# A change to a kernel

A Trainium2 kernel in raw Bass. Each change is traced through the code before it is run; then its result is given, and at the end why.

## The inputs

From the reference program:

~~~python
D_MODEL = 1024
BATCH = 1
SEQ = 512
DEPTH = 1
CHUNK = 64
EPS = 1e-6
GMLP_BLOCK = 128
GMLP_GROUPS = 4
GMLP_GROUP_DIM = 128
GMLP_WIDTH = GMLP_GROUPS * GMLP_GROUP_DIM
HG_HEADS = 8
HG_DK = 128
HG_DV = D_MODEL // HG_HEADS
HG_WIDTH = HG_HEADS * HG_DK
HG_VWIDTH = HG_HEADS * HG_DV
N_BRANCH = 2
D_FF = 4 * D_MODEL
IN_SPLITS = (GMLP_WIDTH, GMLP_WIDTH, HG_WIDTH, HG_WIDTH, HG_VWIDTH, HG_VWIDTH, D_MODEL, D_MODEL)
IN_COLS = sum(IN_SPLITS)
DEPTH_2 = 2
N_EVEN = (DEPTH_2 + 1) // 2
N_ODD = DEPTH_2 // 2
D_FF_2 = 2816
N_MOD = 9
ATT_HEADS = 4
ATT_QK_DIM = 64
ATT_V_DIM = 2 * ATT_QK_DIM
QK_COLS = ATT_HEADS * 2 * ATT_QK_DIM
ATT_WIDTH = ATT_HEADS * ATT_V_DIM
Q_BLOCK = 128
POOL_WINDOWS = (2, 4, 8, 16)
POOL_GROUPS = len(POOL_WINDOWS)
POOL_WIDTH = D_MODEL // 2
POOL_GROUP_DIM = POOL_WIDTH // POOL_GROUPS
AB_IN_WIDTH = 2 * QK_COLS + ATT_WIDTH + POOL_WIDTH
MIX_WIDTH = ATT_WIDTH + POOL_WIDTH
CONV_WIDTH = D_MODEL
CONV_K = 3
_drawn_inputs = setup_inputs
def setup_inputs(seed=0):
    out = dict(first_inputs(seed))
    for name, value in second_inputs(seed + 1).items():
        if name != "x":
            out[name + "_2"] = value
    return out
def setup_inputs(seed=0):
    import zlib
    import numpy as np
    out = dict(_drawn_inputs(seed))
    spreads = {}
    factors = {'gmlp_ln_g': 2.988,
     'gmlp_ln_b': 7.623,
     'hg_norm_g': 2.676,
     'qk_norm_g_2': 8.0,
     'lambda_q1_2': 64.0,
     'lambda_k1_2': 200.0,
     'lambda_q2_2': 4.299,
     'lambda_k2_2': 2.82,
     'subln_g_2': 2.913}
    for name, (base, spread) in spreads.items():
        noise = np.random.default_rng([zlib.crc32(name.encode()), seed]).standard_normal(out[name].shape)
        drawn = base * np.exp(spread * noise) if base else spread * noise
        out[name] = __import__('jax').numpy.asarray(drawn.astype(out[name].dtype))
    for name, factor in factors.items():
        out[name] = (out[name] * factor).astype(out[name].dtype)
    return out
~~~

## The kernel

This version passes the check below. Parts that the changes do not touch are left out, as marked.

~~~python
from contextlib import ExitStack
import concourse.bass as bass
from concourse import mybir
F32 = mybir.dt.float32
F32R = mybir.dt.float32r
I32 = mybir.dt.int32
U8 = mybir.dt.uint8
ALU = mybir.AluOpType
ACT = mybir.ActivationFunctionType
AX = mybir.AxisListType
ds = bass.ds
P = 128
EPS = 1e-6
class Steps:
    def __init__(self, sem, names, reps=1, base=0):
        self.sem, self.names, self.base, self.per = sem, list(names), base, len(names)
        assert len(set(self.names)) == self.per
        self.end = base + reps * self.per
        self.place = {n: k for k, n in enumerate(self.names)}
        self.cursor = 0
    def one(self, name):
        assert self.names[self.cursor % self.per] == name, (name, self.names[self.cursor % self.per])
        self.cursor += 1
        return 1
    def after(self, name, i=0):
        k = self.base + self.place[name] + 1
        return k + i * self.per if isinstance(i, int) else i * self.per + k
    def before(self, i=0):
        return self.base + i * self.per if isinstance(i, int) else i * self.per + self.base
# ... lines 30 to 37 left out
):
    _, S, D = x.shape
    DK = D // P
    NT = S // P
    PAN = 2 * P
    UNIT = DK * PAN
    GW = gmlp_ln_g.shape[1]
    FF = w_ff1.shape[2]
# ... lines 46 to 51 stand in the diff
    AQ = w_ada_2.shape[2] // FFG
    AC = AQ // P
    LAM_INIT = 0.8 - 0.6 * 1.0
    WIN = (2, 4, 8, 16)
    ZU, ZV = 0, GW
    ZQ, ZF, ZI, ZO, GA, GB = (2 * GW + k * D for k in range(6))
    U_HG = 0
    U_GM = U_HG + 4 * PAIRS
    U_MIX = U_GM + 4
    U_OUT = U_MIX + 4 * PAIRS
    U_FF = U_OUT + 4
# ... lines 63 to 83 left out
    with ctx:
        cursor = [(nc.sbuf_usable_end - nc.sbuf_bytes_remaining + 31) // 32 * 32]
        def sb(name, shape, dt, offset=None):
# ... lines 87 to 93 left out
        def sem(name):
            return ctx.enter_context(nc.semaphore(name))
        xT = sb("xT", [P, DK, S], F32)
        w_raw = sb("w_raw", [P, 2, UNIT], F32)
        w_hi = sb("w_hi", [P, 2, UNIT], F32R)
        w_lo = sb("w_lo", [P, 2, UNIT], F32R)
        a_hi = sb("a_hi", [P, DK, S], F32R)
        a_lo = sb("a_lo", [P, DK, S], F32R)
# ... lines 102 to 104 left out
        sq = sb("sq", [P, 2, S], F32)
        stats = sb("stats", [P, 2, S], F32)
        ssq, rstd = stats[:, 0, :], stats[:, 1, :]
# ... lines 108 to 110 left out
        ones = sb("ones", [P, P], F32)
        half_ones = sb("half_ones", [P, P], F32)
        ident = sb("ident", [P, P], F32)
        causal = sb("causal", [P, P], F32)
        cols = sb("cols", [P, 112], F32)
        mod = sb("mod", [P, 2, MODS], F32)
        b_cols = sb("b_cols", [P, 2, MODS], F32)
# ... lines 118 to 121 left out
        eps_col = sb("eps_col", [P, 1], F32)
# ... lines 123 to 131 left out
        def ar(name, shape, dt, kb):
            return sb(name, shape, dt, arena + kb * KB)
# ... lines 134 to 139 left out
        x_in = ar("x_in", [P, NT, D], F32, 0)
        vec_rows = ar("vec_rows", [P, P], F32, 16)
        b_rows = ar("b_rows", [MODS, 2, P], F32, 17)
        xor_i = ar("xor_i", [P, P], I32, 20)
# ... lines 144 to 149 stand in the diff
        zo = ar("zo", [P, 2 * S], F32, 44)
        st = ar("st", [P, 2 * NT, P], F32, 48)
        zi = ar("zi", [P, NT, PAN], F32, 52)
# ... lines 153 to 187 left out
        po = ctx.enter_context(nc.psum_tensor("po", [P, 2, 2, S], F32))
        pm = ctx.enter_context(nc.psum_tensor("pm", [P, 4, S], F32))
        raw_landed = [sem("raw_landed0"), sem("raw_landed1")]
        hi_done = sem("weight_hi_act")
# ... lines 192 to 198 stand in the diff
        ada_landed = [sem("ada_landed0"), sem("ada_landed1")]
        gm_landed = sem("gm_landed")
        at_landed = sem("at_landed")
# ... lines 202 to 207 stand in the diff
        s_r_act, s_r_dve = sem("gates_act"), sem("gates_dve")
        s_h_act, s_h_dve, s_h_pe = sem("hg_act"), sem("hg_dve"), sem("hg_pe")
# ... lines 210 to 214 left out
        s_win = sem("windows_pool")
        s_w_act, s_w_dve = sem("ffn_act"), sem("ffn_dve")
# ... lines 217 to 224 stand in the diff
                hid[:, 0:S], hid[:, S:2 * S]]
        TAIL = ["ffn", "01", "02", "10", "11", "12"]
        H = [slice(0, S // 2), slice(S // 2, S)]
        tail_pe, tail_dve = Steps(s_tail_pe, TAIL), Steps(s_tail_dve, TAIL)
# ... lines 229 to 234 stand in the diff
                names += [f"hi{k}b" for k in range(DK)]
                norm_act[name] = Steps(s_n_act, names, base=ba)
                ba = norm_act[name].end
                names = [f"add{k}" for k in range(DK - 1)] + [f"t{k}{half}" for half in "ab" for k in range(DK)]
                names += [f"lo{k}" for k in range(DK)]
                norm_dve[name] = Steps(s_n_dve, names, base=bd)
                bd = norm_dve[name].end
                norm_pe[name] = Steps(s_n_pe, ["suma", "sumb"], base=bp)
                bp = norm_pe[name].end
# ... lines 244 to 247 left out
            ba = norm_act[name].end
# ... lines 249 to 253 left out
            bd = norm_dve[name].end
            norm_pe[name] = Steps(s_n_pe, ["sum"] + (["plain_sum"] if name == "00" else []), base=bp)
            bp = norm_pe[name].end
# ... lines 257 to 288 left out
        ba, bd = 0, 1
        for l in range(2):
            for j in range(2):
                for g, n in enumerate(GROUPS):
                    ffn_act[l, j, g] = Steps(s_w_act, ["hi"], reps=n // 2, base=ba)
                    ffn_dve[l, j, g] = Steps(s_w_dve, ["lo"], reps=n // 2, base=bd)
                    ba, bd = ffn_act[l, j, g].end, ffn_dve[l, j, g].end
# ... lines 296 to 340 left out
        cv_act = Steps(s_c_act, ["hi"], reps=PAIRS)
# ... lines 342 to 345 left out
        C_MIX, C_FFN, C_FINAL, C_NG, C_CONV, C_PS, C_C, C_SUB, C_HG, C_QG = 0, 8, 16, 24, 72, 96, 100, 108, 109, 110
# ... lines 347 to 355 left out
        x_unit = {"ffn": U_OUT, "00": U_FF + 8 * FFG - 4,
                  "01": U_FFN[0, 0, len(GROUPS) - 1] + GROUPS[-1], "02": U_ABO,
                  "10": U_FFN[0, 1, len(GROUPS) - 1] + GROUPS[-1],
                  "11": U_FFN[1, 0, len(GROUPS) - 1] + GROUPS[-1], "12": U_CO}
        def taken(eng, un, banks=2):
# ... lines 361 to 390 stand in the diff
                kc = src.shape[1]
                dst = w_raw[:, slot, 0:kc * PAN].rearrange("p (k n) -> p k n", k=kc)
                sp.dma_start(dst, src).then_inc(raw_landed[slot], 16)
# ... lines 394 to 401 stand in the diff
            for k, o in enumerate((ZU, ZU + PAN, ZV, ZV + PAN)):
                load(k % 2, 2 * (U_GM + k) - 2, win[:, :, o:o + PAN])
            wua, wub = view(w_up_a[0]), view(w_up_b[0])
            with sp.Fori(1, PAIRS + 1) as i:
                for k, (w, o) in enumerate(((win, GB), (wub, 0), (win, GA), (wua, 0))):
                    load(k % 2, at(i, 8, 2 * (U_MIX + k - 4) - 2), w[:, :, ds(i * PAN + (o - PAN), PAN)])
            def square(w, u0, n=4):
                v = view(w)
                with sp.Fori(0, n // 2) as i:
                    for k in range(2):
                        load(k, at(i, 4, 2 * (u0 + k) - 2), v[:, :, ds(i * 2 * PAN + k * PAN, PAN)])
# ... lines 413 to 434 left out
            def load_heads(slot, un, h):
                sp.wait_ge(lo_done, 2 * un - 2)
                dst = w_raw[:, slot, :].rearrange("p (k two n) -> p k two n", k=DK, two=2)
# ... lines 438 to 457 left out
            for t in range(NT):
                sp.wait_ge(s_o_dve, out_dve.after(f"c{t}"))
                sp.dma_start(out[0, t * P:(t + 1) * P, :], ev[:, t % 2, :]).then_inc(stored[t % 2], 16)
            for s in range(2):
                sp.wait_ge(stored[s], 8 * NT)
        @block.gpsimd
        def _(pool):
            pool.memset(ones[:, :], 1.0).then_inc(consts_ready, 1)
            pool.memset(half_ones[:, :], 0.0).then_inc(consts_ready, 1)
            pool.memset(ident[:, :], 0.0).then_inc(consts_ready, 1)
# ... lines 468 to 477 left out
            pool.iota(xor_i[:, :], pattern=[[0, P]], base=0, channel_multiplier=1).then_inc(consts_ready, 1)
            pool.iota(col_i[:, :], pattern=[[1, P]], base=0, channel_multiplier=0).then_inc(consts_ready, 1)
            pool.iota(dif_i[:, :], pattern=[[1, P]], base=0, channel_multiplier=-1).then_inc(consts_ready, 1)
            pool.memset(zero8[:, :], 0.0).then_inc(consts_ready, 1)
# ... lines 482 to 487 stand in the diff
                    pool.wait_ge(chunk_done, 2 * U_OUT)
                elif o >= 2:
# ... lines 490 to 495 left out
            for g, w in enumerate(WIN):
                src = pu[:, g, :]
                sh = 1
                for m in range(w.bit_length() - 1):
                    dst = hid[:, (m % 2) * S:(m % 2 + 1) * S]
# ... lines 501 to 506 left out
                    pool.tensor_copy(dst[:, 0:sh], src[:, 0:sh]).then_inc(s_win, win_pool.one(f"pb{g}{m}"))
                    src, sh = dst, sh * 2
# ... lines 509 to 517 left out
        def _(pe):
            def product(slot, un, kc, hi, lo, wait_k=None, ks=None, between=None, wait_hi=None):
# ... lines 520 to 559 left out
            def product_tokens(slot, un, wait_k=None, between=None):
# ... lines 561 to 563 left out
                for t in range(NT):
                    if between is not None and t == NT // 2:
                        between()
                    for k in range(DK):
                        if wait_k is not None and t == 0:
                            wait_k(k)
                        if t == 0 and k == DK // 2:
                            pe.wait_ge(lo_done, at(un, 2, 2))
# ... lines 572 to 578 left out
            def product_tail(slot, un, kc, hi, lo, name, wait_k=None):
                pe.wait_ge(lo_done, 2 * un + 1)
                pe.wait_ge(out_taken[slot], un + 2 - slot)
                for b, cols_ in ((0, slice(0, S)), (1, H[0]), (1, H[1])):
                    for k in range(kc):
                        if b == 0 and wait_k is not None:
                            wait_k(k)
                        if b == 0 and k == DK // 2:
                            pe.wait_ge(lo_done, 2 * un + 2)
# ... lines 588 to 593 left out
                        if cols_ is H[1] and k == kc // 2 - 1:
                            pe.wait_ge(norm_dve[name].sem, norm_dve[name].after(f"add{DK - 2}"))
                            pe.matmul(pm[:, 0, H[0]], ones[:, :], ssq[:, H[0]], start=True, stop=False)
                            pe.wait_ge(s_n_act, norm_act[name].after("sq7a"))
                            pe.matmul(pm[:, 0, H[0]], ones[:, :], sq[:, 1, H[0]], start=False, stop=True)\
                                .then_inc(s_n_pe, norm_pe[name].one("suma"))
                    if cols_ is H[0]:
                        mm.then_inc(s_tail_pe, tail_pe.one(name))
                    else:
# ... lines 603 to 619 stand in the diff
                def low_rows(ks):
                    for k in ks:
                        pe.wait_ge(norm_dve[name].sem, norm_dve[name].after(f"lo{k}"))
                        for b in range(2):
                            c = slice(k * PAN + b * P, k * PAN + (b + 1) * P)
                            mm = pe.matmul(po[:, 0, b, :], w_hi[:, 0, c], a_lo[:, k, :],
                                           start=False, stop=(k == DK - 1))
                            if k == DK - 1:
# ... lines 628 to 633 stand in the diff
                    for b in range(2):
                        c = slice(k * PAN + b * P, k * PAN + (b + 1) * P)
                        pe.matmul(po[:, 1, b, :], w_hi[:, 1, c], a_hi[:, k, :], start=(k == 0), stop=False)
# ... lines 637 to 641 left out
                pe.wait_ge(lo_done, 2 * un + 4)
# ... lines 643 to 647 left out
            def norm_sum(name):
                pe.wait_ge(norm_dve[name].sem, norm_dve[name].after(f"add{DK - 3}"))
                pe.matmul(pm[:, 0, :], ones[:, :], ssq[:, :], start=True, stop=False)
                for k in (DK - 2, DK - 1):
                    pe.wait_ge(s_n_act, norm_act[name].after(f"sq{k}"))
                    gains = sum_gain[:, k - (DK - 2), :] if name == "00" else ones[:, :]
                    mm = pe.matmul(pm[:, 0, :], gains, sq[:, k % 2, :], start=False, stop=(k == DK - 1))
                mm.then_inc(s_n_pe, norm_pe[name].one("sum"))
                if name == "00":
                    pe.wait_ge(s_fin_dve, fin_dve.after(f"p{DK - 1}"))
                    pe.matmul(pm[:, 1, :], ones[:, :], plain_ssq, start=True, stop=True)\
                        .then_inc(s_n_pe, norm_pe[name].one("plain_sum"))
            def normed(name):
                return lambda k: pe.wait_ge(norm_dve[name].sem, norm_dve[name].after(f"lo{k}"))
# ... lines 662 to 684 stand in the diff
                    pe.wait_ge(out_taken[slot], at(un, 1, 2 - slot))
                if tokens:
                    o = po[:, slot, :, :].rearrange("p b (t n) -> p (b t) n", n=PAN)
                    t = j // 4
                    for k in range(2 * (j % 4), 2 * (j % 4) + 2):
                        ah, al = a_hi[:, k, t * P:(t + 1) * P], a_lo[:, k, t * P:(t + 1) * P]
# ... lines 691 to 694 left out
                else:
                    b, k = divmod(j, DK)
                    wh = w_hi[:, slot, k * PAN + b * P:k * PAN + (b + 1) * P]
                    wl = w_lo[:, slot, k * PAN + b * P:k * PAN + (b + 1) * P]
                    o = po[:, slot, b, :]
                    pe.matmul(o, wh, a_hi[:, k, :], start=(k == 0), stop=False)
                    pe.matmul(o, wh, a_lo[:, k, :], start=False, stop=False)
# ... lines 702 to 710 stand in the diff
                def ahead(j0, j1):
                    for j in range(j0, j1):
# ... lines 713 to 733 left out
                for h in range(2):
                    for j in range(NT - 1):
                        n = (NT - 1 - j) * P
                        o = (0, 384, 640)[j]
                        dst = pm[:, 2 * h + (j > 0), (0, 0, 256)[j]:(0, 0, 256)[j] + n]
# ... lines 739 to 743 left out
                for h in range(2):
                    for i in range(NT):
                        dst = pm[:, h, i * P:(i + 1) * P]
# ... lines 747 to 1002 left out
        def _(act):
            def done(un):
                act.wait_ge(chunk_done, at(un, 2, 2))
            def weight_hi(un, halves=(0, 1), s=0):
                for h in halves:
                    part = slice(h * UNIT // 2, (h + 1) * UNIT // 2)
                    if h == 0:
                        act.wait_ge(raw_landed[s], at(un - s, 8, 16))
                        if not (isinstance(un, int) and un < 2):
                            act.wait_ge(chunk_done, at(un, 2, -2))
                    act.activation(w_hi[:, s, part], w_raw[:, s, part], ACT.Copy).then_inc(hi_done, 1)
            def log_exp_table():
                act.preload_act_table_set("natural_log_exp_and_others")
            def norm_halves(name, u0):
                na, nd = norm_act[name], norm_dve[name]
                log_exp_table()
                shift = norm_cols(name)[1]
                def square(k, cols_, step):
                    act.activation(sq[:, k % 2, cols_], xT[:, k, cols_], ACT.Square).then_inc(s_n_act, na.one(step))
                def log(half):
                    act.wait_ge(s_n_pe, norm_pe[name].after(f"sum{half}"))
                    c = H["ab".index(half)]
                    act.activation(rstd[:, c], pm[:, "ab".index(half), c], ACT.Ln, bias=eps_col[:, :], scale=1.0 / D)\
                        .then_inc(s_n_act, na.one(f"ln{half}"))
                def root(half):
                    act.wait_ge(s_n_act, na.after(f"ln{half}"))
                    c = H["ab".index(half)]
                    act.activation(rstd[:, c], rstd[:, c], ACT.Exp, scale=-0.5).then_inc(s_n_act, na.one(f"rstd{half}"))
                def hi(k, half):
                    act.wait_ge(nd.sem, nd.after(f"t{k}{half}"))
                    c = H["ab".index(half)]
                    act.activation(a_hi[:, k, c], rows[k][:, c], ACT.Identity, bias=shift[:, k:k + 1])\
                        .then_inc(s_n_act, na.one(f"hi{k}{half}"))
# ... lines 1036 to 1043 left out
                act.wait_ge(nd.sem, nd.after(f"add{DK - 3}"))
# ... lines 1045 to 1061 left out
            def norm(name, u0=None):
                if name in TAIL:
                    norm_halves(name, u0)
                    return
                na, nd = norm_act[name], norm_dve[name]
                log_exp_table()
                for k in range(DK):
                    if u0 is not None and k in (0, 2, 4):
                        weight_hi(u0 + 2 + k // 2, s=(k // 2) % 2)
                    wait_x(act, name, k)
                    if k >= 2:
                        act.wait_ge(nd.sem, nd.after(f"add{k - 2}"))
# ... lines 1074 to 1081 stand in the diff
                    .then_inc(s_n_act, na.one("ln"))
                act.wait_ge(s_n_act, na.after("ln"))
                act.activation(rstd[:, :], rstd[:, :], ACT.Exp, scale=-0.5).then_inc(s_n_act, na.one("rstd"))
                shift = norm_cols(name)[1]
                for k in range(DK):
                    act.wait_ge(nd.sem, nd.after(f"t{k}"))
# ... lines 1088 to 1096 stand in the diff
                    act.activation(plain_rstd, pm[:, 1, :], ACT.Ln, bias=eps_col[:, :], scale=1.0 / D)\
                        .then_inc(s_n_act, na.one("plain_ln"))
# ... lines 1099 to 1109 stand in the diff
                s = m % 2
                done(p * 4 + (U_HG + m))
                if m == 3:
                    act.activation(zi[:, :, :], po[:, s, :, :].rearrange("p b (t n) -> p (b t) n", n=PAN), ACT.Copy)\
# ... lines 1114 to 1117 left out
            def gate_step(p, step):
                if step == "e":
                    act.wait_ge(s_r_dve, fr_dve.after("a", p))
                    act.activation(ev[:, 1, :], ev[:, 1, :], ACT.Exp).then_inc(s_r_act, fr_act.one("e"))
# ... lines 1122 to 1137 left out
                elif step == "k":
                    act.wait_ge(s_r_dve, fr_dve.after("t", p))
                    act.activation(kk[:, :], ev[:, 0, :], ACT.Exp).then_inc(s_r_act, fr_act.one("k"))
# ... lines 1141 to 1171 left out
            def pair(p, more):
# ... lines 1173 to 1201 left out
                for h in range(2):
                    for j in range(NT - 1):
                        for i in range(j + 1, NT):
                            o = (0, 384, 640)[j] + (i - 1 - j) * P
                            src = cum[:, h * S + i * P:h * S + (i + 1) * P]
                            dst = eq[:, h, o:o + P]
# ... lines 1208 to 1372 left out
            def exps(n):
# ... lines 1374 to 1376 left out
                for r in range(2):
                    act.activation(pr[:, n % 2, r, 0:N], pm[:, r, 0:N], ACT.Exp,
                                   bias=small[:, 8 + 2 * (n % 2) + r:9 + 2 * (n % 2) + r],
# ... lines 1380 to 1458 left out
        def _(dve):
            def done(un):
                dve.wait_ge(chunk_done, at(un, 2, 2))
            def weight_lo(un, halves=(0, 1), s=0):
                for h in halves:
                    part = slice(h * UNIT // 2, (h + 1) * UNIT // 2)
                    dve.wait_ge(hi_done, at(un, 2, h + 1))
                    dve.tensor_tensor(w_lo[:, s, part], w_raw[:, s, part], w_hi[:, s, part].bitcast(F32),
                                      ALU.subtract).then_inc(lo_done, 1)
            def add_squares(name, chunks):
                na, nd = norm_act[name], norm_dve[name]
                for k in chunks:
                    dve.wait_ge(s_n_act, na.after(f"sq{k}"))
                    if k:
                        dve.wait_ge(nd.sem, nd.after(f"add{k - 1}"))
                    if name == "00" and k == 0:
                        ins = dve.tensor_scalar(ssq[:, :], sq[:, 0, :], square_gain[:, 0:1], None, ALU.mult)
                    elif name == "00":
                        ins = dve.scalar_tensor_tensor(ssq[:, :], sq[:, k % 2, :], square_gain[:, k:k + 1], ssq[:, :],
                                                       ALU.mult, ALU.add)
                    elif k == 0:
                        ins = dve.tensor_copy(ssq[:, :], sq[:, 0, :])
                    else:
                        ins = dve.tensor_tensor(ssq[:, :], ssq[:, :], sq[:, k % 2, :], ALU.add)
                    ins.then_inc(nd.sem, nd.one(f"add{k}"))
                    if name == "00":
                        add_plain(k)
# ... lines 1486 to 1493 left out
            def norm_halves(name, u0, rest):
                na, nd = norm_act[name], norm_dve[name]
                gain, shift = norm_cols(name)
                def t(k, half):
                    c = H["ab".index(half)]
                    dve.scalar_tensor_tensor(rows[k][:, c], xT[:, k, c], gain[:, k:k + 1], rstd[:, c],
                                             ALU.mult, ALU.mult).then_inc(nd.sem, nd.one(f"t{k}{half}"))
# ... lines 1501 to 1506 left out
                dve.wait_ge(s_n_act, na.after("rstdb"))
                for k in range(DK):
                    t(k, "b")
                for k in range(DK):
                    dve.wait_ge(s_n_act, na.after(f"hi{k}b"))
                    dve.scalar_tensor_tensor(a_lo[:, k, :], rows[k], shift[:, k:k + 1], a_hi[:, k, :].bitcast(F32),
                                             ALU.add, ALU.subtract).then_inc(nd.sem, nd.one(f"lo{k}"))
                weight_lo(u0 + 5, s=1)
            def norm(name, u0=None):
                na, nd = norm_act[name], norm_dve[name]
                gain, shift = norm_cols(name)
                if name == "00":
                    add_plain(DK - 2)
                    add_plain(DK - 1)
                dve.wait_ge(s_n_act, na.after("rstd"))
                def t(k):
                    if k >= 2:
                        dve.wait_ge(nd.sem, nd.after(f"lo{k - 2}"))
                    dve.scalar_tensor_tensor(nt[:, k % 2, :], xT[:, k, :], gain[:, k:k + 1], rstd[:, :],
                                             ALU.mult, ALU.mult).then_inc(nd.sem, nd.one(f"t{k}"))
                def lo(k):
                    dve.wait_ge(s_n_act, na.after(f"hi{k}"))
                    dve.scalar_tensor_tensor(a_lo[:, k, :], nt[:, k % 2, :], shift[:, k:k + 1],
                                             a_hi[:, k, :].bitcast(F32), ALU.add, ALU.subtract)\
                        .then_inc(nd.sem, nd.one(f"lo{k}"))
                t(0)
                for k in range(1, DK):
                    t(k)
                    lo(k - 1)
# ... lines 1536 to 1544 stand in the diff
                    if then is not None and v:
                        add_squares(then, (2 * v - 2, 2 * v - 1))
                    s = (u0 + v) % 2
                    dve.wait_ge(out_taken[s], u0 + v - s + 2)
                    def gated(b, cols_=slice(0, S), s=s, v=v):
# ... lines 1550 to 1557 left out
                    if v == 3 and then in TAIL:
                        dve.wait_ge(s_tail_pe, tail_pe.after(then))
                        gated(1, H[0]).then_inc(s_tail_dve, tail_dve.one(then))
                        add_squares(then, (DK - 2,))
                        def rest():
                            dve.wait_ge(chunk_done, 2 * (u0 + 3) + 2)
                            gated(1, H[1]).then_inc(out_taken[s], 1)
# ... lines 1565 to 1568 left out
                    if v < 2 or (more and (v == 2 or then is None)):
                        weight_lo(u0 + v + 2, s=s)
                    if beside is not None:
                        beside(v)
            for s in (s_h_dve, s_m_dve, s_f_dve, s_w_dve):
                dve.sem_inc(s, 1)
# ... lines 1575 to 1585 stand in the diff
            dve.reciprocal(c_act[:, :], c_act[:, :]).then_inc(s_pre_dve, pre_dve.one("c2"))
# ... lines 1587 to 1601 stand in the diff
            dve.wait_ge(masks_ready, 2)
            for v in range(LV):
                h = HALVES[v]
# ... lines 1605 to 1613 left out
            def decay(p, step):
                if step == "a":
                    dve.wait_ge(out_taken[0], p * 4 + (U_HG + 4))
# ... lines 1617 to 1639 left out
            def exponents(v, semaphore, steps):
                h = HALVES[v]
                c3, d3 = halves(cum[:, :], h), halves(de[:, v % 2, :], h)
# ... lines 1643 to 1648 left out
            def pair(p, more):
# ... lines 1650 to 1653 left out
                def keep(v):
                    if v == LV:
                        kept, mask, got = st[:, :, :], level_mask[:, v, :].unsqueeze(1), level_scores(v)
                        shape = [P, 2 * NT, P]
                    else:
# ... lines 1659 to 1662 left out
                        shape = [P, 2 * NT, P // (2 * h), h]
# ... lines 1664 to 1699 left out
                for h in range(2):
                    if h:
                        scores_there(LV - 1)
                    c3 = cum[:, h * S:h * S + 384].rearrange("p (t n) -> p t n", n=P)
# ... lines 1704 to 1776 left out
            def branches(i, first=False):
                u0 = i * 4 + U_MIX
                for v in range(2):
# ... lines 1780 to 1782 left out
                    dst = hid[:, :] if v == 0 else ev[:, 1, :]
# ... lines 1784 to 2154 left out
    for i, (shape, dtype) in enumerate(_OUTS):
# ... lines 2156 to 2161 left out
~~~

## The check

Each version is built for the chip and then run in the instruction-level simulator with its race detector on. The run must end, and the outputs must be finite and agree with the reference within bounds. A version can fail by a data race, a semaphore race, a deadlock, NaN or inf, wrong values, a read of memory that it has not written, or a refusal by the build. The simulator fills memory that was never written with NaN and refuses most reads of bytes that still belong to an earlier tile.

## Change 1, to the kernel above

~~~diff
--- before.py
+++ after.py
@@ -46,6 +46,7 @@
     FFG = FF // D
     FF2 = ffn_wg_2.shape[3]
     PAIRS = D // PAN
+    QUADS = DK // 2
     HALVES = [64, 32, 16, 8, 4, 2, 1]
     LV = len(HALVES)
     MODS = w_ada_2.shape[2] // P
@@ -144,6 +145,7 @@
         col_i = ar("col_i", [P, P], I32, 21)
         dif_i = ar("dif_i", [P, P], I32, 22)
         gt_f = ar("gt_f", [P, P], F32, 23)
+        sq_mix = ar("sq_mix", [P, 2, QUADS, S], F32, 32)
         cum = ar("cum", [P, 2 * S], F32, 32)
         kk = ar("kk", [P, 2 * S], F32, 36)
         qq = ar("qq", [P, 2 * S], F32, 40)
@@ -192,7 +194,8 @@
         lo_done = sem("weight_lo_dve")
         chunk_done = sem("chunk_done")
         out_taken = [sem("out_taken0"), sem("out_taken1")]
-        x_landed = sem("x_landed")
+        x_landed = [sem("x_landed0"), sem("x_landed1")]
+        first_landed = sem("first_landed")
         vec_landed = sem("vec_landed")
         consts_ready = sem("consts_ready")
         masks_ready = sem("masks_ready")
@@ -202,6 +205,7 @@
         query_landed = [sem("query_landed0"), sem("query_landed1")]
         stored = [sem("stored0"), sem("stored1")]
         s_pre_pe, s_pre_dve, s_pre_act = sem("pre_pe"), sem("pre_dve"), sem("pre_act")
+        s_pre_pool = sem("pre_pool")
         s_n_act, s_n_dve, s_n_pe = sem("norm_act"), sem("norm_dve"), sem("norm_pe")
         s_fin_dve = sem("final_norm_dve")
         s_tail_pe, s_tail_dve = sem("tail_half_pe"), sem("tail_half_dve")
@@ -217,8 +221,11 @@
         s_a_act, s_a_dve, s_a_pe = sem("at_act"), sem("at_dve"), sem("at_pe")
         s_c_act, s_c_dve = sem("cv_act"), sem("cv_dve")
         s_o_pe, s_o_dve = sem("out_pe"), sem("out_dve")
-        pre_pe = Steps(s_pre_pe, ["vec", "b0", "b1"] + [f"x{k}" for k in range(DK)])
-        pre_dve = Steps(s_pre_dve, ["zero", "vec", "b0", "b1", "c1", "c2", "c3"] + [f"x{k}" for k in range(DK)])
+        pre_pe = Steps(s_pre_pe, [f"x{j}a" for j in range(QUADS)] + [f"x{j}b" for j in range(QUADS - 1)]
+                       + ["vec", f"x{QUADS - 1}b", "b0", "b1"])
+        pre_dve = Steps(s_pre_dve, ["zero"] + [f"x{j}a" for j in range(QUADS)] + [f"x{j}b" for j in range(QUADS - 1)]
+                        + ["vec", f"x{QUADS - 1}b", "b0", "b1", "c1", "c2", "c3"])
+        pre_pool = Steps(s_pre_pool, [f"add{j}{half}" for half in "ab" for j in (0, 2)])
         pre_act = Steps(s_pre_act, ["ec"])
         NORMS = ["mix", "ffn", "00", "01", "02", "10", "11", "12"]
         rows = [nt[:, 0, :], nt[:, 1, :], ev[:, 0, 0:S], ev[:, 0, S:2 * S], ev[:, 1, 0:S], ev[:, 1, S:2 * S],
@@ -229,6 +236,18 @@
         norm_act, norm_dve, norm_pe = {}, {}, {}
         ba = bd = bp = 0
         for name in NORMS:
+            if name == "mix":
+                names = ["sq0a", "sq1a", "sq2a", "sq3a", "sq0b", "sq1b", "lna", "rstda", "sq2b", "sq3b"]
+                names += ["hi0a", "hi1a", "hi2a", "hi3a", "lnb", "hi4a", "rstdb", "hi5a", "hi6a", "hi7a"]
+                names += [f"hi{k}b" for k in range(DK)]
+                norm_act[name] = Steps(s_n_act, names, base=ba)
+                ba = norm_act[name].end
+                names = [f"t{k}{half}" for half in "ab" for k in range(DK)] + [f"lo{k}" for k in range(DK)]
+                norm_dve[name] = Steps(s_n_dve, names, base=bd)
+                bd = norm_dve[name].end
+                norm_pe[name] = Steps(s_n_pe, ["suma", "sumb"], base=bp)
+                bp = norm_pe[name].end
+                continue
             if name in TAIL:
                 names = [f"sq{k}" for k in range(DK - 1)] + ["sq7a", "lna", "rstda", "hi0a", "hi1a", "sq7b"]
                 names += ["hi2a", "hi3a", "lnb", "hi4a", "rstdb", "hi5a", "hi6a", "hi7a"]
@@ -361,30 +380,14 @@
             s = un % 2
             eng.wait_ge(out_taken[s], un - s + 2 + banks)
         def wait_x(eng, name, k):
-            if name == "mix":
-                eng.wait_ge(s_pre_dve, pre_dve.after(f"x{k}"))
-            else:
-                taken(eng, x_unit[name] + k // 2, k % 2 + 1)
+            taken(eng, x_unit[name] + k // 2, k % 2 + 1)
         block = ctx.enter_context(nc.Block())
         @block.sync
         def _(sp):
-            sp.dma_start(x_in[:, :, :], x[0].rearrange("(t p) d -> p t d", p=P)).then_inc(x_landed, 16)
-            rows = [
-                (0, norm_mix.rearrange("a (k p) -> (a k) p", p=P)),
-                (8, norm_ffn.rearrange("a (k p) -> (a k) p", p=P)),
-                (16, final_norm.rearrange("(k p) -> k p", p=P)),
-                (24, norm_g_2.rearrange("l j (k p) -> (l j k) p", p=P)),
-                (72, conv_w_2.rearrange("a j (k p) -> (a j k) p", p=P)),
-                (96, pool_scale_2.rearrange("a (k p) -> (a k) p", p=P)),
-                (100, c_2.rearrange("a (k p) -> (a k) p", p=P)),
-                (108, subln_g_2),
-                (109, hg_norm_g),
-            ]
-            for at_row, src in rows:
-                sp.dma_start(vec_rows[at_row:at_row + src.shape[0], :], src).then_inc(vec_landed, 16)
             for h in range(2):
-                sp.dma_start(vec_rows[110:112, 64 * h:64 * h + 64], qk_norm_g_2[0]).then_inc(vec_landed, 16)
-            sp.dma_start(b_rows[:, :, :], b_ada_2.rearrange("l (k p) -> k l p", p=P)).then_inc(vec_landed, 16)
+                sp.dma_start(x_in[:, 2 * h:2 * h + 2, :],
+                             x[0, 2 * h * P:2 * (h + 1) * P, :].rearrange("(t p) d -> p t d", p=P))\
+                    .then_inc(x_landed[h], 16)
             def load(slot, free, src):
                 if free is not None:
                     sp.wait_ge(lo_done, free)
@@ -394,8 +397,12 @@
             def view(w):
                 return w.rearrange("(k p) n -> p k n", p=P)
             win = view(w_in[0])
-            for k, o in enumerate((ZF, ZQ, ZO, ZI)):
-                load(k % 2, 2 * k - 2 if k >= 2 else None, win[:, :, o:o + PAN])
+            for h, landed in enumerate((first_landed, raw_landed[0])):
+                c = slice(h * DK // 2, (h + 1) * DK // 2)
+                sp.dma_start(w_raw[:, 0, h * UNIT // 2:(h + 1) * UNIT // 2].rearrange("p (k n) -> p k n", k=DK // 2),
+                             win[:, c, ZF:ZF + PAN]).then_inc(landed, 16)
+            for k, o in enumerate((ZQ, ZO, ZI)):
+                load((k + 1) % 2, 2 * k if k else None, win[:, :, o:o + PAN])
             with sp.Fori(1, PAIRS) as i:
                 for k, o in enumerate((ZF, ZQ, ZO, ZI)):
                     load(k % 2, at(i, 8, 2 * (U_HG + k) - 2), win[:, :, ds(i * PAN + o, PAN)])
@@ -482,6 +489,11 @@
             pool.memset(eps_col[:, :], EPS).then_inc(consts_ready, 1)
             pool.memset(one_col[:, :], 1.0).then_inc(consts_ready, 1)
             pool.memset(eps2_col[:, :], EPS * EPS).then_inc(consts_ready, 1)
+            for h, half in enumerate("ab"):
+                for j in (0, 2):
+                    pool.wait_ge(s_n_act, norm_act["mix"].after(f"sq{j + 1}{half}"))
+                    pool.tensor_tensor(sq_mix[:, h, j, :], sq_mix[:, h, j, :], sq_mix[:, h, j + 1, :], ALU.add)\
+                        .then_inc(s_pre_pool, pre_pool.one(f"add{j}{half}"))
             for o in range(2 * FFG * DK):
                 l, g, k = o // (FFG * DK), o // DK % FFG, o % DK
                 if o == 0:
@@ -603,17 +615,20 @@
                         mm.then_inc(chunk_done, 1)
                 pe.matmul(pm[:, 1, H[1]], ones[:, :], ssq[:, H[1]], start=True, stop=False)
             def first_products(un, name):
-                pe.wait_ge(lo_done, 2 * un + 2)
                 pe.wait_ge(out_taken[0], un + 2)
                 for half, cols_ in zip("ab", H):
                     for k in range(DK):
+                        if half == "a" and k in (0, DK // 2):
+                            pe.wait_ge(lo_done, 2 * un + 1 + (k > 0))
                         pe.wait_ge(s_n_act, norm_act[name].after(f"hi{k}{half}"))
                         for b in range(2):
                             c = slice(k * PAN + b * P, k * PAN + (b + 1) * P)
                             pe.matmul(po[:, 0, b, cols_], w_hi[:, 0, c], a_hi[:, k, cols_],
                                       start=(k == 0 and half == "a"), stop=False)
                             pe.matmul(po[:, 0, b, cols_], w_lo[:, 0, c], a_hi[:, k, cols_], start=False, stop=False)
-                        if half == "a" and k == 2:
+                        if half == "a" and k == 2 and name == "mix":
+                            first_sum_of(1)
+                        elif half == "a" and k == 2:
                             pe.wait_ge(s_n_act, norm_act[name].after("sq7b"))
                             pe.matmul(pm[:, 1, H[1]], ones[:, :], sq[:, 1, H[1]], start=False, stop=True)\
                                 .then_inc(s_n_pe, norm_pe[name].one("sumb"))
@@ -628,6 +643,10 @@
                                 mm.then_inc(chunk_done, 1)
                 low_rows(range(3))
                 pe.wait_ge(out_taken[1], un + 2)
+                if name == "mix":
+                    for j in range(2, QUADS):
+                        pe.wait_ge(s_pre_dve, pre_dve.after(f"x{j}b"))
+                        pe.wait_ge(s_n_act, norm_act["mix"].after(f"sq{j}b"))
                 for k in range(DK):
                     if k in (0, DK // 2):
                         pe.wait_ge(hi_done, 2 * un + 3 + (k > 0))
@@ -662,23 +681,40 @@
             def normed_hi(name):
                 return lambda k: pe.wait_ge(s_n_act, norm_act[name].after(f"hi{k}"))
             pe.wait_ge(consts_ready, 15)
-            pe.wait_ge(s_pre_dve, pre_dve.after("zero"))
+            def turn(j, h):
+                dst = pm[:, j, :] if h == 0 else po[:, j // 2, j % 2, :]
+                for b in range(2):
+                    for t in range(2):
+                        mm = pe.transpose(dst[:, (2 * b + t) * P:(2 * b + t + 1) * P],
+                                          x_in[:, 2 * h + t, (2 * j + b) * P:(2 * j + b + 1) * P], ident[:, :])
+                mm.then_inc(s_pre_pe, pre_pe.one(f"x{j}{'ab'[h]}"))
+            def first_sum_of(h):
+                for j in (0, 2):
+                    pe.wait_ge(s_pre_pool, pre_pool.after(f"add{j}{'ab'[h]}"))
+                    for b in range(2):
+                        mm = pe.matmul(pm[:, h, H[h]], ones[:, :], sq_mix[:, h, j, H[b]],
+                                       start=(j == 0 and b == 0), stop=(j == 2 and b == 1))
+                mm.then_inc(s_n_pe, norm_pe["mix"].one(f"sum{'ab'[h]}"))
+            pe.wait_ge(x_landed[0], 16)
+            for j in range(QUADS):
+                turn(j, 0)
+            pe.wait_ge(x_landed[1], 16)
+            for j in range(QUADS - 1):
+                turn(j, 1)
             pe.wait_ge(vec_landed, 12 * 16)
-            pe.transpose(pm[:, 0, 0:112], vec_rows[0:112, :], ident[0:112, 0:112])\
+            pe.wait_ge(s_pre_dve, pre_dve.after("x2a"))
+            pe.wait_ge(s_n_act, norm_act["mix"].after("sq2a"))
+            pe.transpose(pm[:, 2, 0:112], vec_rows[0:112, :], ident[0:112, 0:112])\
                 .then_inc(s_pre_pe, pre_pe.one("vec"))
+            turn(QUADS - 1, 1)
+            pe.wait_ge(s_pre_dve, pre_dve.after("x3a"))
+            pe.wait_ge(s_n_act, norm_act["mix"].after("sq3a"))
             for l in range(2):
-                pe.transpose(pm[:, 1 + l, 0:MODS], b_rows[:, l, :], ident[0:MODS, 0:MODS])\
+                if l == 1:
+                    pe.wait_ge(s_pre_dve, pre_dve.after("vec"))
+                pe.transpose(pm[:, 3 - l, 0:MODS], b_rows[:, l, :], ident[0:MODS, 0:MODS])\
                     .then_inc(s_pre_pe, pre_pe.one(f"b{l}"))
-            pe.wait_ge(x_landed, 16)
-            for k in range(DK):
-                if k < 3:
-                    pe.wait_ge(s_pre_dve, pre_dve.after(["vec", "b0", "b1"][k]))
-                elif k >= 4:
-                    pe.wait_ge(s_pre_dve, pre_dve.after(f"x{k - 4}"))
-                for t in range(NT):
-                    mm = pe.transpose(pm[:, k % 4, t * P:(t + 1) * P], x_in[:, t, k * P:(k + 1) * P], ident[:, :])
-                mm.then_inc(s_pre_pe, pre_pe.one(f"x{k}"))
-            norm_sum("mix")
+            first_sum_of(0)
             def sixteenth(slot, un, tokens, j):
                 if j == 0:
                     pe.wait_ge(lo_done, at(un, 2, 2))
@@ -702,9 +738,11 @@
                     mm = pe.matmul(o, wl, a_hi[:, k, :], start=False, stop=(k == DK - 1))
                 if j % 8 == 7:
                     mm.then_inc(chunk_done, 1)
-            product(0, U_HG, DK, a_hi, a_lo, normed("mix"), wait_hi=normed_hi("mix"))
-            for m in (1, 2):
-                product(m % 2, U_HG + m, DK, a_hi, a_lo)
+            for j in range(2):
+                pe.wait_ge(s_pre_dve, pre_dve.after(f"x{j}b"))
+                pe.wait_ge(s_n_act, norm_act["mix"].after(f"sq{j}b"))
+            first_products(U_HG, "mix")
+            product(0, U_HG + 2, DK, a_hi, a_lo)
             product_tokens(1, U_HG + 3)
             def pair(p, tokens):
                 u0 = p * 4 + (U_HG + 4)
@@ -1074,8 +1112,6 @@
                         if name == "00":
                             act.wait_ge(s_fin_dve, fin_dve.after(f"p{k - 2}"))
                     act.activation(sq[:, k % 2, :], xT[:, k, :], ACT.Square).then_inc(s_n_act, na.one(f"sq{k}"))
-                if name == "mix":
-                    weight_hi(0, s=0)
                 act.wait_ge(s_n_pe, norm_pe[name].after("sum"))
                 floor = eps2_col if name == "00" else eps_col
                 act.activation(rstd[:, :], pm[:, 0, :], ACT.Ln, bias=floor[:, :], scale=1.0 / D)\
@@ -1088,9 +1124,7 @@
                     act.activation(a_hi[:, k, :], nt[:, k % 2, :], ACT.Identity, bias=shift[:, k:k + 1])\
                         .then_inc(s_n_act, na.one(f"hi{k}"))
                     if k in (2, 4):
-                        if name == "mix":
-                            weight_hi(1, (k // 2 - 1,), s=1)
-                        elif u0 is not None:
+                        if u0 is not None:
                             weight_hi(u0 + 5, (k // 2 - 1,), s=1)
                 if name == "00":
                     act.wait_ge(s_n_pe, norm_pe[name].after("plain_sum"))
@@ -1099,11 +1133,73 @@
                     act.wait_ge(s_n_act, na.after("plain_ln"))
                     act.activation(plain_rstd, plain_rstd, ACT.Exp, scale=-0.5)\
                         .then_inc(s_n_act, na.one("plain_rstd"))
+            vectors = [
+                (0, norm_mix.rearrange("a (k p) -> (a k) p", p=P)),
+                (8, norm_ffn.rearrange("a (k p) -> (a k) p", p=P)),
+                (16, final_norm.rearrange("(k p) -> k p", p=P)),
+                (24, norm_g_2.rearrange("l j (k p) -> (l j k) p", p=P)),
+                (72, conv_w_2.rearrange("a j (k p) -> (a j k) p", p=P)),
+                (96, pool_scale_2.rearrange("a (k p) -> (a k) p", p=P)),
+                (100, c_2.rearrange("a (k p) -> (a k) p", p=P)),
+                (108, subln_g_2),
+                (109, hg_norm_g),
+            ]
+            for at_row, src in vectors:
+                act.dma_start(vec_rows[at_row:at_row + src.shape[0], :], src).then_inc(vec_landed, 16)
+            for h in range(2):
+                act.dma_start(vec_rows[110:112, 64 * h:64 * h + 64], qk_norm_g_2[0]).then_inc(vec_landed, 16)
+            act.dma_start(b_rows[:, :, :], b_ada_2.rearrange("l (k p) -> k l p", p=P)).then_inc(vec_landed, 16)
             log_exp_table()
+            def first_norm():
+                na, nd = norm_act["mix"], norm_dve["mix"]
+                def square(j, half):
+                    act.wait_ge(s_pre_pe, pre_pe.after(f"x{j}{half}"))
+                    src = pm[:, j, :] if half == "a" else po[:, j // 2, j % 2, :]
+                    act.activation(sq_mix[:, "ab".index(half), j, :], src, ACT.Square)\
+                        .then_inc(s_n_act, na.one(f"sq{j}{half}"))
+                def log(half):
+                    act.wait_ge(s_n_pe, norm_pe["mix"].after(f"sum{half}"))
+                    c = H["ab".index(half)]
+                    act.activation(rstd[:, c], pm[:, "ab".index(half), c], ACT.Ln, bias=eps_col[:, :], scale=1.0 / D)\
+                        .then_inc(s_n_act, na.one(f"ln{half}"))
+                def root(half):
+                    act.wait_ge(s_n_act, na.after(f"ln{half}"))
+                    c = H["ab".index(half)]
+                    act.activation(rstd[:, c], rstd[:, c], ACT.Exp, scale=-0.5).then_inc(s_n_act, na.one(f"rstd{half}"))
+                def hi(k, half):
+                    act.wait_ge(nd.sem, nd.after(f"t{k}{half}"))
+                    c = H["ab".index(half)]
+                    act.activation(a_hi[:, k, c], rows[k][:, c], ACT.Copy).then_inc(s_n_act, na.one(f"hi{k}{half}"))
+                def first_weight_hi(h):
+                    act.wait_ge((first_landed, raw_landed[0])[h], 16)
+                    part = slice(h * UNIT // 2, (h + 1) * UNIT // 2)
+                    act.activation(w_hi[:, 0, part], w_raw[:, 0, part], ACT.Copy).then_inc(hi_done, 1)
+                for j in range(QUADS):
+                    square(j, "a")
+                square(0, "b")
+                square(1, "b")
+                first_weight_hi(0)
+                log("a")
+                root("a")
+                square(2, "b")
+                square(3, "b")
+                hi(0, "a")
+                hi(1, "a")
+                first_weight_hi(1)
+                hi(2, "a")
+                hi(3, "a")
+                log("b")
+                hi(4, "a")
+                root("b")
+                for k in range(5, DK):
+                    hi(k, "a")
+                for k in range(DK):
+                    hi(k, "b")
+                weight_hi(1, s=1)
+            first_norm()
             act.wait_ge(s_pre_dve, pre_dve.after("vec"))
             act.activation(c_act[:, :], cols[:, C_C:C_C + DK], ACT.Exp, scale=-1.0)\
                 .then_inc(s_pre_act, pre_act.one("ec"))
-            norm("mix")
             def flat(buf):
                 return buf.rearrange("p b n -> p (b n)")
             def evac(m, p):
@@ -1536,9 +1632,7 @@
                     if k == DK - 2 and u0 is not None:
                         weight_lo(u0 + 5, (0,), s=1)
                 lo(DK - 1)
-                if name == "mix":
-                    weight_lo(1, s=1)
-                elif u0 is not None:
+                if u0 is not None:
                     weight_lo(u0 + 5, (1,), s=1)
             def residual(u0, gates=None, then=None, more=True, beside=None):
                 for v in range(4):
@@ -1575,11 +1669,48 @@
             for s in range(2):
                 dve.sem_inc(out_taken[s], 2)
             dve.memset(small[:, :], 0.0).then_inc(s_pre_dve, pre_dve.one("zero"))
-            dve.wait_ge(s_pre_pe, pre_pe.after("vec"))
-            dve.tensor_copy(cols[:, :], pm[:, 0, 0:112]).then_inc(s_pre_dve, pre_dve.one("vec"))
+            def turned(j, half):
+                dve.wait_ge(s_pre_pe, pre_pe.after(f"x{j}{half}"))
+                src = pm[:, j, :] if half == "a" else po[:, j // 2, j % 2, :]
+                dve.tensor_copy(xT[:, 2 * j:2 * j + 2, H["ab".index(half)]], src.rearrange("p (b n) -> p b n", b=2))\
+                    .then_inc(s_pre_dve, pre_dve.one(f"x{j}{half}"))
+            def first_norm():
+                na, nd = norm_act["mix"], norm_dve["mix"]
+                def t(k, half):
+                    c = H["ab".index(half)]
+                    dve.scalar_tensor_tensor(rows[k][:, c], xT[:, k, c], cols[:, C_MIX + k:C_MIX + k + 1], rstd[:, c],
+                                             ALU.mult, ALU.mult).then_inc(nd.sem, nd.one(f"t{k}{half}"))
+                for j in range(QUADS):
+                    turned(j, "a")
+                for j in range(QUADS - 1):
+                    turned(j, "b")
+                dve.wait_ge(s_pre_pe, pre_pe.after("vec"))
+                dve.tensor_copy(cols[:, :], pm[:, 2, 0:112]).then_inc(s_pre_dve, pre_dve.one("vec"))
+                weight_lo(0, (0,), s=0)
+                dve.wait_ge(s_pre_dve, pre_dve.after("vec"))
+                dve.wait_ge(s_n_act, na.after("rstda"))
+                t(0, "a")
+                t(1, "a")
+                turned(QUADS - 1, "b")
+                t(2, "a")
+                t(3, "a")
+                weight_lo(0, (1,), s=0)
+                for k in range(4, DK):
+                    if k == DK - 2:
+                        dve.wait_ge(s_pre_dve, pre_dve.after(f"x{QUADS - 1}b"))
+                    t(k, "a")
+                dve.wait_ge(s_n_act, na.after("rstdb"))
+                for k in range(DK):
+                    t(k, "b")
+                for k in range(DK):
+                    dve.wait_ge(s_n_act, na.after(f"hi{k}b"))
+                    dve.tensor_tensor(a_lo[:, k, :], rows[k], a_hi[:, k, :].bitcast(F32), ALU.subtract)\
+                        .then_inc(nd.sem, nd.one(f"lo{k}"))
+                weight_lo(1, s=1)
+            first_norm()
             for l in range(2):
                 dve.wait_ge(s_pre_pe, pre_pe.after(f"b{l}"))
-                dve.tensor_copy(b_cols[:, l, :], pm[:, 1 + l, 0:MODS]).then_inc(s_pre_dve, pre_dve.one(f"b{l}"))
+                dve.tensor_copy(b_cols[:, l, :], pm[:, 3 - l, 0:MODS]).then_inc(s_pre_dve, pre_dve.one(f"b{l}"))
             dve.wait_ge(s_pre_act, pre_act.after("ec"))
             dve.tensor_scalar(c_act[:, :], c_act[:, :], 1.0, None, ALU.add).then_inc(s_pre_dve, pre_dve.one("c1"))
             dve.wait_ge(s_pre_dve, pre_dve.after("c1"))
@@ -1587,15 +1718,8 @@
             dve.wait_ge(s_pre_dve, pre_dve.after("c2"))
             dve.tensor_tensor(c_act[:, :], c_act[:, :], cols[:, C_C:C_C + DK], ALU.mult)\
                 .then_inc(s_pre_dve, pre_dve.one("c3"))
-            for k in range(DK):
-                dve.wait_ge(s_pre_pe, pre_pe.after(f"x{k}"))
-                dve.tensor_copy(xT[:, k, :], pm[:, k % 4, :]).then_inc(s_pre_dve, pre_dve.one(f"x{k}"))
-                if 1 <= k <= DK - 2:
-                    add_squares("mix", (k - 1,))
             def halves(buf, h):
                 return buf.rearrange("p (b n) -> p b n", n=2 * h)
-            weight_lo(0, s=0)
-            norm("mix")
             dve.wait_ge(consts_ready, 15)
             dve.tensor_tensor(xor_i[:, :], xor_i[:, :], col_i[:, :], ALU.bitwise_xor).then_inc(masks_ready, 1)
             dve.tensor_scalar(gt_f[:, :], dif_i[:, :], 0.0, None, ALU.is_gt).then_inc(masks_ready, 1)
~~~

### Trace

1. The hunks, in order.
- `QUADS` is 4.
- `sq_mix` is [P,2,4,512] F32 at arena 32 KB. It takes 16 KB, the bytes of `cum`, `kk`, `qq` and `zo`'s start boundary at 48-4=44 onward.
- `x_landed` splits in two; `first_landed` and `s_pre_pool` are new.
- `pre_pe`, `pre_dve` and the "mix" step lists are rewritten; `pre_pool` is new.
- `wait_x` loses its "mix" branch.
- SP loads x in two halves and the first weight unit in two halves. The vector DMAs move to the ACT queue.
- Pool adds four pairs of squares.
- `first_products` now serves "mix", with finer `lo_done` waits.
- PE transposes x half a into pm banks 0-3 and half b into the four po banks. vec goes to pm bank 2, b0 to bank 3, b1 to bank 2.
- ACT and DVE get `first_norm`; the old norm hooks, copies and squares go.

2. Does `sq_mix` meet live bytes? `x_in` spans 0-16 KB, `vec_rows` and `b_rows` start at 16 and 17, and the masks lie at 20-24. `sq_mix` spans 32-48. `cum`, `kk`, `qq` and `zo` come from pair work that needs the finished norm, and the last reader of `sq_mix` is the sum on PE, before `sumb`. That is closed for the printed buffers; other arena names are left out.

3. Weight counts. The first half lands in `first_landed` (16), the second in `raw_landed[0]` (16), so slot 0 still totals 16 for its first unit. ZQ goes to slot 1 with no wait, ZO to slot 0 at `lo_done` 2, ZI to slot 1 at `lo_done` 4, as before. `hi_done` goes 1, 2 from `first_weight_hi`, then 3, 4 from `weight_hi(1, s=1)`. DVE waits for 1, 2, 3, 4. Half 0 is columns 0-1023, which is k=0..3 with PAN 256. PE waits for `lo_done` 1 at k=0 and 2 at k=4. This agrees.

4. Vector DMAs: nine, plus two, plus one gives 12, and PE waits 12*16. The full total is awaited, so the mixture of completions does no harm.

5. Step order against the asserts.
- PE: x0a-x3a, x0b-x2b, vec, x3b, b0, b1. It matches `pre_pe`.
- DVE: zero, x0a-x3a, x0b-x2b, vec, x3b, b0, b1, c1-c3. It matches.
- ACT: sq0a-3a, sq0b, sq1b, lna, rstda, sq2b, sq3b, hi0a-3a, lnb, hi4a, rstdb, hi5a-7a, hi0b-7b. It matches.
- Pool: add0a, add2a, add0b, add2b. It matches the comprehension, whose outer loop is the half.
- DVE norm steps: t0a-7a, t0b-7b, lo0-7. It matches.

6. Shapes. `turn` places block (b,t) at column (2b+t)*128, so each bank holds two chunks of 256 tokens. DVE views it as `p (b n)` with b=2 into `xT[:, 2j:2j+2, H]`. The sum takes `sq_mix[:, h, j, H[b]]` for j 0 and 2, where Pool has already added j+1. All eight chunks enter over four matmuls, start on the first and stop on the last. The sum over D is complete.

7. PSUM overwrites. vec in bank 2 waits for x2a and sq2a. b0 in bank 3 waits for x3a and sq3a. b1 in bank 2 waits for DVE's vec. `suma` in bank 0 comes after x3a on `s_pre_dve` and after sq3a; those cover x0a and sq0a. `sumb` in bank 1 likewise. po banks 0-1 wait for x0b, x1b, sq0b and sq1b before `first_products`; po banks 2-3 wait for j=2,3 inside it. Every PE write after a read is ordered.

8. Do two readers of one bank collide? `square(j, half)` on ACT and `turned(j, half)` on DVE wait for the same `x{j}{half}` and read the same bank at once. The Trainium skill's PSUM page says that a ScalarE read beside a VectorE read of one bank and quadrant raises a collision on silicon. Nothing printed orders them: DVE's copy needs no ACT step, and ACT's square needs no DVE step. For the check, both are reads and neither changes bytes, so an ordinary race rule about conflicting accesses has no write to report. Whether the simulator also reports read against read the lines do not show. This stays open as the chief risk.

9. Could PE, ACT and DVE wait in a ring? PE reaches `suma` after DVE's vec copy, which needs only PE's vec. DVE's `weight_lo(0, (0,))` needs `hi_done` 1, issued by ACT before log a. DVE then waits for rstda, which ACT gives after suma. ACT's sq3b needs PE x3b, issued earlier. ACT's hi0a and hi1a need t0a and t1a. `first_weight_hi(1)` then frees DVE's second `weight_lo`. ACT's log b waits for sumb, which PE issues after hi2a at k=2; hi2a precedes log b. add2b needs sq3b, which is earlier still. hi4a needs t4a, which DVE reaches once `hi_done` is 2. rstdb comes before DVE's t0b. No ring forms.

10. Same-engine dependences on DVE. `t` reads `cols` and `xT` after a wait for vec, count 9, covering x0a through x2b. x3b is awaited at k=6, before t6b and t7b. The a-half of chunks 6 and 7 came with x3a. `lo{k}` waits for hi{k}b, which rests on t{k}b. ACT's `root` waits for its own log.

11. Scratch rows. DVE writes `rows[0]` only after rstda, so every `x_in` transpose has finished. ACT's `evac` writes later wait for `chunk_done` 2, which follows low_rows and therefore lo7. `hid` and `ev` placements are left out.

12. The removed shift: ACT uses Copy instead of Identity with a bias, and DVE subtracts without it. The "mix" value of `norm_cols` is left out; an RMS norm with only `norm_mix` fits a zero shift. PE's dropped wait for zero is covered later by x2a.

13. First unit products: `out_taken[0]` and `[1]` are 2 from DVE's `sem_inc`, which meets un+2 with un=0. `first_products` yields units 0 and 1, then `product(0, U_HG + 2)` and the token unit follow. The b copies on DVE come later than before, but pm banks 2-3 have no printed PE writer until the pair work, which needs later DVE steps.

14. Forecast: counts, orders and overwrites close. The riskiest access is the unordered pair of ACT and DVE reads of one bank in step 8. No printed line orders that pair; PE's waits on both readers close only the following overwrite. A pass is the more likely result, with a bank conflict as the main alternative.

Verdict before the run: it passes the check (chance of passing: 71 in 100).

### Result

The version failed with a data race.

~~~text
PsumBankConflict: PSUM bank conflict (core 0): Activation READ(pm) and the earlier DVE READ(pm) both use PSUM bank 4, partitions 0-31, and nothing orders them: the earlier instruction is DVE instruction #2 and engine Activation is only synchronized with DVE instructions through #0.
Prior Instruction I-12400 : DVE TensorCopy wait:S[pre_pe]>=1 out=[dt.float32@xT_49_set:[[4096, 128], [512, 2], [1, 256]]] in=[dt.float32@pm_set:[[2048, 128], [1, 512]]]  update:S[pre_dve]++1
Current Instruction I-10120 : ACT Activation wait:S[pre_pe]>=1 out=[dt.float32@sq_mix_94_set:[[4096, 128], [1, 512]]] in=[dt.float32@pm_set:[[2048, 128], [1, 512]], 0, 1, 0] func=ActivationFunctionType.Square  update:S[norm_act]++1
~~~

## Trying a fix

Step 8 found it. The message's bank 4 is `pm[:, 0, :]`: DVE I-12400 is `turned(0, "a")`, ACT I-10120 is `square(0, "a")`, both waiting only `pre_pe` 1. ACT must follow DVE; the reverse would ring through `sq2b`, `suma`, `b1` and `vec`. The shared helper covers all eight banks.

~~~diff
--- before.py
+++ after.py
@@ -1155,4 +1155,5 @@
                 def square(j, half):
                     act.wait_ge(s_pre_pe, pre_pe.after(f"x{j}{half}"))
+                    act.wait_ge(s_pre_dve, pre_dve.after(f"x{j}{half}"))
                     src = pm[:, j, :] if half == "a" else po[:, j // 2, j % 2, :]
                     act.activation(sq_mix[:, "ab".index(half), j, :], src, ACT.Square)\
~~~

Each square now starts after DVE's copy of the same bank, in `pm` and in `po`. DVE reaches `x2b` without ACT's `b` squares, and `x3b` needs only `rstda`, which ACT gives before `sq3b`, so no ring forms. No count changes. The remaining risk is a second fault hidden by this early stop, such as an overlap of `rows` with the masks in arena lines left out. Chance of passing: 82 in 100.

The patched version passed the check.

The run confirms that an order from DVE's copy to ACT's square satisfies the check; the patched version was not run on a chip. The patch cures the fault and gives up the overlap of the two reads; at (3, b) the square now also waits for `t0a` and `t1a`, which DVE runs before that copy. At (2, b) the new wait adds nothing. The forecast's "`x3b` needs only `rstda`" is false: DVE also waits for `hi_done` 1 and PE's `x3b`, neither of which needs `sq3b`.

## Why change 1 failed

The deciding rule is that two engines may not use one PSUM bank in the same partitions unordered, even to read. The message enforces it, and the Trainium skill's PSUM page says the same per bank and quadrant. Before change 1, ACT squared `xT` in SBUF after `wait_x`, so DVE's copy was the only reader of the transposed `x` in PSUM.

A chip would be harmed if the reads overlap: that page measured ScalarE read against VectorE read raising the collision, mostly with wrong data. This kernel on a chip: not run.

The trace in hindsight. Step 8 found the exact pair, then went wrong at "an ordinary race rule about conflicting accesses has no write to report". It leaned on the view that the check judges only bytes changed, though it left read against read open. The check runs with the race detector on, and the PSUM page, cited in that same step, counts reads against reads. With the pair already found unordered, a failure by a data race was the better forecast in step 14.

Step 8's "DVE's copy needs no ACT step, and ACT's square needs no DVE step" is also too wide. It holds for the pair that failed, but DVE's x3b copy comes after its wait for `rstda`, and ACT's `sq2b` and `sq3b` come after `suma`, which needs DVE's `vec`. Since `vec` follows the x2b copy, the pair (2, b) was already ordered.

Step 7's "Every PE write after a read is ordered" holds, but it covers only later overwrites, not the two readers against each other, as step 14 itself says.

Step 1 is imprecise on `sq_mix`: 32 to 48 KB covers `cum`, `kk`, `qq` and the whole 4 KB of `zo`, not merely its start. The recount of steps 3 to 6 and of count 9 in step 10 holds.

To carry over. When a change lets two of TensorE, ScalarE and VectorE use one PSUM bank in the same 32-partition quadrant, look for an order between the two accesses, whichever bytes they touch; the absence of a write does not make the pair safe. Two readers released by the same semaphore increment, as here, have no order from it.
